# A change to a kernel

A Trainium2 kernel in raw Bass. Each change is traced through the code before it is run; then its result is given, and at the end why.

## The inputs

From the reference program:

~~~python
D_MODEL = 2048
BATCH = 1
SEQ = 256
DEPTH = 2
DEC_BATCH = 8
DEC_SEQ = 1
PAST_LEN = 2048
PAGE_SIZE = 128
N_A_LAYERS = DEPTH // 2
N_B_LAYERS = DEPTH - N_A_LAYERS
SSM_GROUP = 16
SSM_GROUPS = D_MODEL // SSM_GROUP
SSM_STATE = 64
DT_MIN = 0.001
DT_MAX = 0.1
N_HEADS = 16
HEAD_DIM = D_MODEL // N_HEADS
N_KV_HEADS = 4
GQA_REP = N_HEADS // N_KV_HEADS
CMP_BLOCK = 32
CMP_STRIDE = 16
CMP_PARTS = CMP_BLOCK // CMP_STRIDE
CMP_HIDDEN = HEAD_DIM
SLC_BLOCK = 64
N_SELECT = 16
WINDOW = 512
WIN_QBLOCK = 128
SLC_QBLOCK = 32
ROPE_THETA = 10000.0
ATTN_SCALE = HEAD_DIM ** -0.5
D_FF = -(-8 * D_MODEL // (3 * 256)) * 256
PLE_DIM = 256
NORM_EPS = 1e-6
NEG_INF = -1e30
FORCED_SCORE = 1e9
kernel_name = 'yoco_s5_nsa_decode_step'
~~~

## The kernel

This version passes the check below. Parts that the changes do not touch are left out, as marked.

~~~python
from contextlib import ExitStack
import concourse.bass as bass
import numpy as np
from concourse import mybir
F32, F32R, I32 = mybir.dt.float32, mybir.dt.float32r, mybir.dt.int32
ALU, ACT, AX = mybir.AluOpType, mybir.ActivationFunctionType, mybir.AxisListType
ds = bass.ds
P = 128
D, TP, TS, DEPTH = 2048, 256, 8, 2
T = TP + TS
KC = D // P
FF = 5632
# ... lines 13 to 15 left out
GRP, ST = 16, 64
NQ = 64
# ... lines 18 to 23 left out
MAGIC = 12582912.0
# ... lines 25 to 31 left out
RING = 4
# ... lines 33 to 35 left out
SLOT = UK * UN
def shape_constants():
# ... lines 38 to 51 left out
    out["iota"] = np.tile(np.arange(16, dtype=f), (P, 1))
    par = (np.arange(P) // GRP) % 2
    cm = np.zeros((P, 2, 2), f)
    cm[np.arange(P), 0, par], cm[np.arange(P), 1, par] = 1, -1
# ... lines 56 to 72 left out
class Sbuf:
    def __init__(self, nc, base):
        self.nc, self.at = nc, base
    def __call__(self, name, shape, dtype=F32, at=None):
# ... lines 77 to 81 left out
        assert where + size <= 229344, (name, where + size)
        return self.nc.alloc_sbuf_tensor_at(name, list(shape), dtype, offset=where)
def trunk_kernel(nc, io, out):
    sem_of = {}
    stack = ExitStack()
    def sem(name):
        if name not in sem_of:
            sem_of[name] = stack.enter_context(nc.semaphore(name))
        return sem_of[name]
    sb = Sbuf(nc, 16512)
# ... lines 92 to 98 left out
    WH = sb("w_head", [P, RING, SLOT], F32R)
    wl_at = sb.at
    WL = sb("w_rest", [P, RING, SLOT], F32R)
# ... lines 102 to 118 left out
    ONES = sb("ones", [P, P])
    IDENT = sb("ident", [P, P])
    ROPET = sb("ropet", [P, 2, T])
    EPSB = sb("eps_bias", [P, 8])
    PT = sb("page_table", [1, P], I32)
    region = sb.at
    NMIX, NFFN, NPLE, NKV_GAIN, NFIN = (0, 1), (2, 3), (4, 5), 6, 7
    ROWS_H, ROWS_L, rl_at = [None, None], [None, None], None
    NROW = P + 2
# ... lines 128 to 133 stand in the diff
    FIN = sb("ssm_last", [P, 2, NQ, 1 + TS])
    tail_at = sb.at
    W2V = sb("w2v", [P, P])
    GEL = sb("cmp_hidden", [P, 2 * P])
    CMPO = sb("cmp_out", [P, 2 * P])
    ROPC = sb("ropec", [P, 2, P])
# ... lines 140 to 145 stand in the diff
    BCT = sb("bc_t", [P, 2, 4, P])
    CMASK = sb("cmask", [P, 2, 2])
    IOTA = sb("iota16", [P, 16])
    gb_at = sb.at
    GB = sb("turned", [P, 2, 2, TP])
    M12 = sb("prod_pool", [P, 2, 2, TP])
    HNC = sb("normed_chunk", [P, 2, T])
    RTMP = sb("rope_tmp", [P, 2 * P], at=rt_at)
    ARGA = sb("turns_hi", [P, NQ, 16], at=ph_at)
    ARGB = sb("turns_lo", [P, NQ, 16], at=pl_at)
    XRI = sb("state_ri", [P, 2, 2, 2, T], at=hn_at)
    TAB = sb("sines", [P, 2, 2, 2, TP], at=zb_at)
# ... lines 158 to 164 stand in the diff
    VEC = sb("vec_nat", [P, 2, P], at=rl_at + 8192)
    AN = sb("a_nat", [NQ, 3, P], at=rl_at + 9216)
    LD = sb("logdt_nat", [NQ, 2], at=rl_at + 10752)
    S0 = sb("s0_nat", [P, 2, 4, P], at=rl_at + 10784)
    TAPS_FIRST = sb("taps_first", [P, RING, SLOT], at=xh_at)
# ... lines 170 to 175 stand in the diff
    KVT = sb("kv_t", [P, 6, G, T], at=region)
    QT = sb("q_t", [P, NH, T], at=region + 6 * 4 * T * 4)
    sb.at = att_at
    VNAT = sb("v_rows", [P, 2, 2, G * DH])
    KCP = sb("k_cmp_p", [P, 64])
# ... lines 181 to 195 left out
    sb.at = scratch
# ... lines 197 to 200 left out
    RTW = sb("new_scores", [P, 2, TS * G])
# ... lines 202 to 214 left out
    at = sb.at
    sb.at = 16512 + KC * T * 4
# ... lines 217 to 219 left out
    BD = sb("own_head", [P, TS * G])
# ... lines 221 to 230 left out
    assert sb.at <= xl_at + KC * T * 4
    YN = sb("y_rows", [P, 2, D], at=region)
    YS = sb("y_rows_s", [TS, D], at=region + 2 * D * 4)
    sb.at = at
    PSUM = stack.enter_context(nc.psum_tensor("psum", [P, 8, 512], F32))
# ... lines 236 to 276 left out
    raw_ready = [sem(f"raw_ready{k}") for k in range(RING)]
    units_used, head_done, rest_done = sem("units_used"), sem("head_done"), sem("rest_done")
    free_a, free_b = sem("free_a"), sem("free_b")
    x_done, sq_done, ssq_done = sem("x_done"), sem("sq_done"), sem("ssq_done")
    norm_sum, rt_done, rstd_done = sem("norm_sum"), sem("rt_done"), sem("rstd_done")
    hn_done, xh_done, xl_done = sem("hn_done"), sem("xh_done"), sem("xl_done")
    glu_sig, prod_done, hh_done, hl_done = (sem(n) for n in ("glu_sig", "prod_done", "hh_done", "hl_done"))
# ... lines 284 to 291 stand in the diff
    cmp_tp, cmp_head, cmp_rest, cmp_part, cmp_gelu, cmp_mm2, cmp_out, cmp_kept, rope_part = (
        sem(n) for n in ("cmp_tp", "cmp_head", "cmp_rest", "cmp_part", "cmp_gelu", "cmp_mm2", "cmp_out", "cmp_kept", "rope_part"))
    pool_t1, dve_ks, pool_fs, act_abs, act_tab = (sem(n) for n in ("pool_t1", "dve_ks", "pool_fs", "act_abs", "act_tab"))
    hn_chunk, pe_bu, pe_xs_first, pe_xs, act_x, pool_rot, dve_n, dve_g, dve_scan, pool_der, dve_n2, dve_h, pool_hs, pe_y, pool_fin = (
        sem(n) for n in ("hn_chunk", "pe_bu", "pe_xs_first", "pe_xs", "act_x", "pool_rot", "dve_n", "dve_g", "dve_scan", "pool_der", "dve_n2", "dve_h", "pool_hs", "pe_y", "pool_fin"))
    shift_stored = sem("shift_stored")
    y_sum, y_gelu, b_prod, arg_ready, stored = (sem(n) for n in ("y_sum", "y_gelu", "b_prod", "arg_ready", "stored"))
    def load_unit(sp, u, src, first=False):
        if not (u.known and u.n < RING) and not first:
            sp.wait_ge(rest_done, u.n - (RING - 1))
        sp.dma_start(RAW[:, u.slot, :].rearrange("p (k n) -> p k n", k=src.shape[1]), src).then_inc(raw_ready[u.slot], 16)
    def split_head(act, u):
        act.wait_ge(raw_ready[u.slot], 16 * u.turn)
        if not (u.known and u.n < TAP_UNITS + RING):
            act.wait_ge(units_used, u.n - (RING - 1) - TAP_UNITS)
        nc.scalar.activation(WH[:, u.slot, :], RAW[:, u.slot, :], ACT.Copy).then_inc(head_done, 1)
    def split_rest(dve, u):
        dve.wait_ge(head_done, u.n + 1)
        nc.vector.tensor_tensor(WL[:, u.slot, :], RAW[:, u.slot, :], WH[:, u.slot, :].bitcast(F32),
                                ALU.subtract).then_inc(rest_done, 1)
    def group_matmuls(pe, ph, i, c0, kunits, bank, heads, rests, ready):
        for ku in range(kunits):
            u = Unit(ph.base, ph.per, i, c0 + ku)
            pe.wait_ge(rest_done, u.n + 1)
            for kk in range(UK):
# ... lines 317 to 319 left out
                for n in range(4):
                    w = slice(kk * UN + n * P, kk * UN + (n + 1) * P)
                    o = PSUM[:, bank + n, 0:T]
                    nc.tensor.matmul(o, WH[:, u.slot, w], heads[:, k, :], start=k == 0, stop=False)
                    nc.tensor.matmul(o, WH[:, u.slot, w], rests[:, k, :], start=False, stop=False)
                    last = nc.tensor.matmul(o, WL[:, u.slot, w], heads[:, k, :], start=False,
                                            stop=k == UK * kunits - 1)
            last.then_inc(units_used, 1)
    NORMS = {"mix0": 0, "ffn0": 1, "ple0": 2, "kv": 3, "ffn1": 4, "ple1": 5, "fin": 6}
# ... lines 329 to 331 left out
    def norm_bank(name):
        return PSUM[:, SUM_BANK if name == "mix0" else 0, 0:T]
    def rms_pe(pe, name):
        k = NORMS[name]
        pe.wait_ge(free_a, by_name[NEXT_PHASE[name]].groups if name in NEXT_PHASE else ngr)
        for j in range(4):
            pe.wait_ge(ssq_done, 4 * (k - 1) + j + 1)
            last = nc.tensor.matmul(norm_bank(name), ONES[:, :], SSQ[:, j, :], start=j == 0, stop=j == 3)
        last.then_inc(norm_sum, 1)
    def rms_act(act, name):
        k = NORMS[name]
        nc.scalar.activation(EPSB[:, 3:4], EPSB[:, 0:1], ACT.Sqrt)
        act.wait_ge(norm_sum, k + 1)
        nc.scalar.activation(RT[:, :], norm_bank(name), ACT.Sqrt, scale=1.0 / D, bias=EPSB[:, 0:1]).then_inc(rt_done, 1)
    def rms_dve(dve, name):
        k = NORMS[name]
        dve.wait_ge(rt_done, k + 1)
        nc.vector.reciprocal(RSTD[:, :], RT[:, :]).then_inc(rstd_done, 1)
        dve.wait_ge(rstd_done, k + 1)
    def norm_act(act, name, used=None):
# ... lines 352 to 354 left out
        for c in range(KC):
            act.wait_ge(hn_done, n + c + 1)
            nc.scalar.activation(XH[:, c, :], HN[:, c % 4, :], ACT.Copy).then_inc(xh_done, 1)
    def norm_dve(dve, name, gain):
        m = XLS.get(name)
        def rest(c):
            dve.wait_ge(xh_done, m + c + 1)
            nc.vector.tensor_tensor(XL[:, c, :], HN[:, c % 4, :], XH[:, c, :].bitcast(F32),
                                    ALU.subtract).then_inc(xl_done, 1)
# ... lines 364 to 373 left out
    def square_act(act, k, chunks, done, count):
        act.wait_ge(done, count)
# ... lines 376 to 380 left out
    def weight(name, i, half):
        def cols(w, at, rows=None):
# ... lines 383 to 385 left out
        if name == "glu":
            return cols(io["ssm_w_glu"][0], i * UN + half * D)
# ... lines 388 to 418 left out
        def body(i, wait=True):
# ... lines 420 to 456 left out
    def start_sp(sp):
        sp.dma_start(IDENT[:, :], io["k_ident"]).then_inc(ld["const"], 16)
        for k, name in enumerate(("ssm_a_re", "ssm_a_im")):
            sp.dma_start(AN[:, k, :], io[name][0].rearrange("(q e) p -> q (e p)", e=2)).then_inc(ld["ssm"], 16)
        sp.dma_start(LD[:, :], io["ssm_log_dt"][0].rearrange("(q e) -> q e", e=2)).then_inc(ld["ssm"], 16)
        sp.dma_start(PT[:, :], io["page_table"].rearrange("(o b) n -> o (b n)", o=1)).then_inc(ld["pt"], 16)
        sp.dma_start(IOTA[:, :], io["k_iota"]).then_inc(ld["iota"], 16)
        for k, name in enumerate(("state_ssm_re", "state_ssm_im")):
            sp.dma_start(S0[:, k, :, :], io[name][0].rearrange("(k b) (q e) p -> (b q) k (e p)", b=2, e=2)).then_inc(ld["s0"], 16)
        sp.wait_ge(ld["pt"], 16)
    def start_pool_loads(pool):
        def rows(x, n):
            return x.rearrange("(c p) -> c p", p=P) if n == 1 else x.rearrange("l (c p) -> (l c) p", p=P)
        for name, at in (("norm_mix_g", 0), ("norm_ffn_g", 32), ("norm_ple_g", 64)):
            pool.dma_start(VEC[at:at + 32, 0, :], rows(io[name], 2)).then_inc(ld["vec"], 16)
        for name, at in (("norm_kv_g", 96), ("norm_final_g", 112)):
            pool.dma_start(VEC[at:at + 16, 0, :], rows(io[name], 1)).then_inc(ld["vec"], 16)
        for name, at, n in (("ssm_d", 0, 16), ("ssm_b_glu", 16, 32)):
            pool.dma_start(VEC[at:at + n, 1, :], rows(io[name], 2)).then_inc(ld["vec"], 16)
        for name, at in (("cmp_k_b1", 48), ("cmp_v_b1", 49)):
            pool.dma_start(VEC[at:at + 1, 1, :], io[name].rearrange("(a p) -> a p", a=1)).then_inc(ld["vec"], 16)
        pool.dma_start(CMASK[:, :, :], io["k_cmask"]).then_inc(ld["late"], 16)
        pool.dma_start(W2K[:, 0, :], io["cmp_k_w2"]).then_inc(ld["late"], 16)
        pool.dma_start(W2K[:, 1, 0:64], io["cmp_k_w2"][:, 64:128]).then_inc(ld["late"], 16)
        pool.dma_start(W2K[:, 1, 64:128], io["cmp_k_w2"][:, 0:64]).then_inc(ld["late"], 16)
        pool.dma_start(W2V[:, :], io["cmp_v_w2"]).then_inc(ld["late"], 16)
        pool.dma_start(ROPC[:, :, :], io["k_ropec"]).then_inc(ld["late"], 16)
        pool.dma_start(ROPET[:, :, :], io["k_ropet"]).then_inc(ld["late"], 16)
    SUM_BANK = 3
    def x_bank(c):
        return 4 + c % 3
    def start_pe(pe):
        def turn(bank, ins):
            for src, at in ins:
# ... lines 491 to 493 left out
        def x_job(c):
            if c % 4 == 0:
                pe.wait_ge(ld_x[c // 4], 32 if c == 0 else 16)
            if c >= 3:
                if c - 3 < X_BY_DVE:
                    pe.wait_ge(x_evac_dve, c - 2)
                else:
# ... lines 501 to 534 stand in the diff
        nc.vector.memset(EPSB[:, 1:2], -HALFPI).then_inc(ones_done, 1)
        nc.vector.memset(CMPO[:, :], 0.0)
        dve.wait_ge(ld["ssm"], L_SSM)
        nc.vector.tensor_copy(AN[:, 2, :].rearrange("q (e p) -> q e p", e=2),
                              LD[:, :].unsqueeze(2).to_broadcast([NQ, 2, ST])).then_inc(par_dve, 1)
        dve.wait_ge(tp_done, 1)
        nc.vector.tensor_copy(PR[:, 0:3, :], PSUM[:, 7, 0:3 * NQ].rearrange("p (k q) -> p k q", k=3)).then_inc(tp_evac, 1)
        for c in range(X_BY_DVE):
# ... lines 543 to 561 stand in the diff
            act.dma_start(XN[:, :, sl], io["x_prompt"][0].rearrange("(q p) d -> p q d", p=P)[:, :, sl]).then_inc(ld_x[q], 16)
            if q == 0:
                act.dma_start(XS[:, :], io["x_sample"].rearrange("b o d -> (b o) d")).then_inc(ld_x[0], 16)
        for u in range(RING):
            act.dma_start(TAPS_FIRST[:, u, :].rearrange("p (t h) -> p t h", h=P),
                          w1[0][8 * u:8 * u + 8].rearrange("t d h -> d t h")).then_inc(raw_ready[u], 16)
# ... lines 568 to 578 stand in the diff
        act.wait_ge(x_evac_dve, X_BY_DVE)
# ... lines 580 to 604 stand in the diff
        par_steps[0] += 1
        ins.then_inc(arg_ready, 1)
        dve.wait_ge(arg_ready, par_steps[0])
    def tt_par(dve, o, a, b, op):
        link_par(dve, nc.vector.tensor_tensor(o, a, b, op))
    def rounded_par(dve, o, a, tmp):
        link_par(dve, nc.vector.tensor_scalar(tmp, a, MAGIC, -MAGIC, ALU.add, ALU.add))
        tt_par(dve, o, a, tmp, ALU.subtract)
    def small(k):
        return PSF[:, k, :]
    def par(k):
        return PR[:, k, :]
    def turns_step_dve(dve):
        V, s, r = nc.vector, small, par
        dve.wait_ge(par_act, 1)
        V.tensor_tensor(s(0), r(3), r(0), ALU.mult).then_inc(par_dve, 1)
        tt_par(dve, s(1), r(3), r(1), ALU.mult)
        link_par(dve, V.tensor_scalar(s(2), s(1), INV2PI, MAGIC, ALU.mult, ALU.add))
        link_par(dve, V.tensor_scalar(s(2), s(2), -MAGIC, None, ALU.add))
        link_par(dve, V.scalar_tensor_tensor(out=s(3), in0=s(2), scalar=-TWOPI_A, in1=s(1), op0=ALU.mult, op1=ALU.add))
        link_par(dve, V.scalar_tensor_tensor(out=s(3), in0=s(2), scalar=-TWOPI_B, in1=s(3), op0=ALU.mult, op1=ALU.add))
        link_par(dve, V.tensor_scalar(s(4), s(3), INV2PI, None, ALU.mult))
        link_par(dve, V.tensor_scalar(s(4), s(4), 0.5, -0.5, ALU.min, ALU.max))
        link_par(dve, V.tensor_scalar(s(6), s(4), 0.25, None, ALU.add))
        link_par(dve, V.tensor_scalar(s(7), s(6), MAGIC, -MAGIC, ALU.add, ALU.add))
# ... lines 630 to 646 stand in the diff
            tt_par(dve, o, a, b, op)
        dve.wait_ge(par_act, 4)
        tt(r(7), r(4), r(6), ALU.mult)
        tt(r(8), r(4), r(5), ALU.mult)
        link_par(dve, V.tensor_scalar(s(1), r(7), -1.0, None, ALU.add))
        tt(s(2), r(0), r(0), ALU.mult)
        tt(s(3), r(1), r(1), ALU.mult)
        tt(s(2), s(2), s(3), ALU.add)
        link_par(dve, V.reciprocal(s(2), s(2)))
        tt(s(3), s(1), r(0), ALU.mult)
        tt(s(6), r(8), r(1), ALU.mult)
        tt(s(3), s(3), s(6), ALU.add)
        tt(r(9), s(3), s(2), ALU.mult)
        tt(s(3), r(8), r(0), ALU.mult)
# ... lines 661 to 666 stand in the diff
        tt(tmp[0], re, h_re, ALU.mult)
        tt(tmp[1], im, h_im, ALU.mult)
        tt(tmp[2], re, h_im, ALU.mult)
        tt(tmp[3], im, h_re, ALU.mult)
# ... lines 671 to 677 stand in the diff
    def carried_at(p, t, h):
        at = 2 * P + TS * (2 * t + h)
        return mm_bank(p + LEAD if p < NPAIR - 1 else NITEM - 1), slice(at, at + TS)
    def mm_bank(k):
        return 2 if k % 2 == 0 else 7
# ... lines 683 to 688 left out
        at = 32 * (2 * (p % 2) + t)
        return slice(at, at + 32)
    def head_rows(k, u, g):
        return ROWS_H[k % 2][:, :, g, 32 * u:32 * u + 32].rearrange("p s (q n) -> p s q n", n=8)
    def rest_rows(k, u, g):
        return ROWS_L[k % 2][:, :, g, 32 * u:32 * u + 32].rearrange("p s (q n) -> p s q n", n=8)
# ... lines 695 to 710 left out
    def load_next_taps(sp, at):
        for u in range(at, at + 2):
            if u >= 2:
                sp.wait_ge(rest_done, RING + u - 1)
            sp.dma_start(TAPS_NEXT[:, u % 2, :].rearrange("p (t h) -> p t h", h=P),
                         w1[1][8 * u:8 * u + 8].rearrange("t d h -> d t h")).then_inc(raw_ready[u], 16)
# ... lines 717 to 725 left out
    def stage1_sp(sp):
# ... lines 727 to 737 left out
        sp.dma_start(PN[:, :, :, :], io["p_prompt"].rearrange("l o (q p) d -> p l (o q) d", p=P)).then_inc(ld["p"], 16)
        sp.dma_start(PS_[:, :, :], io["p_sample"].rearrange("l b o d -> b l (o d)")).then_inc(ld["p"], 16)
    def turn_pages_pe(pe, k, lo, hi):
        if k >= NITEM:
            return
        for m in range(lo, hi):
            u, g, n = m // 2, m % 2, 8 * k + m
            if g == 0:
                pe.wait_ge(page_ready[u], 64 * (k + 1))
            if n >= 2:
                pe.wait_ge(cmp_rest, n - 1)
            for q in range(4):
                last = nc.tensor.transpose(PSUM[:, n % 2, q * P:(q + 1) * P], RAW[:, u, 256 * q + g * DH:256 * q + (g + 1) * DH], IDENT[:, :])
            last.then_inc(cmp_tp, 1)
    def taps_pe(pe, k, part):
# ... lines 753 to 760 left out
        if k % (2 * NKV) == 0:
            pe.wait_ge(rest_done, RING * (k // (2 * NKV)) + part + 1)
        o = PSUM[:, mm_bank(k), 0:2 * P]
        for t in range(8 * part, 8 * part + 8):
            w = slice(t % 8 * P, (t % 8 + 1) * P)
            sh = t // 16
            hi, lo = (r[k % 2][:, t % 16, :, sh:sh + P] for r in (ROWS_H, ROWS_L))
            nc.tensor.matmul(o, WH[:, part, w], hi, start=t == 0, stop=False)
            nc.tensor.matmul(o, WH[:, part, w], lo, start=False, stop=False)
            last = nc.tensor.matmul(o, WL[:, part, w], hi, start=False, stop=t == TAPS - 1)
        last.then_inc(cmp_part, 1)
    def second_pe(pe, k):
        if not 0 <= k < NITEM:
            return
        bank, at = second_at(k)
        pe.wait_ge(cmp_gelu, k + 1)
        if bank == SECOND_BANK:
            if k >= 1:
                pe.wait_ge(cmp_out, k)
            else:
                pe.wait_ge(ld["late"], L_LATE)
# ... lines 782 to 791 left out
    def turn_bc_pe(pe, c):
# ... lines 793 to 795 left out
        done = 2 * c - 1 + LEAD - 1
        if done >= 1:
            pe.wait_ge(cmp_out, done)
# ... lines 799 to 822 left out
    def carried_pe(pe, p, t, done):
# ... lines 824 to 831 left out
        last.then_inc(done, 1)
# ... lines 833 to 843 left out
                last = nc.tensor.matmul(PSUM[r, Y_BANK, 0:T], BCT[:, c % 2, 2 + h, r], XRI[:, p % 2, t, h, :], start=h == 0, stop=h == 1)
        last.then_inc(pe_y, 1)
    def stage1_pe(pe):
        for k in range(NITEM):
            p = k - LEAD
# ... lines 849 to 854 stand in the diff
            taps_pe(pe, k, 2)
            turn_pages_pe(pe, k + 1, 4, 6)
            if k == NITEM - 1:
                turn_embeds_pe(pe, DEPTH, 2 * DEPTH)
                second_pe(pe, k - 1)
# ... lines 860 to 862 left out
            turn_pages_pe(pe, k + 1, 6, 8)
# ... lines 864 to 870 left out
    def turn_embeds_pe(pe, lo, hi):
        pe.wait_ge(ld["p"], 32)
# ... lines 873 to 880 left out
    def heads_act(act, k, lo, hi):
        if k >= NITEM:
            return
        for m in range(lo, hi):
            n = 8 * k + m
            act.wait_ge(cmp_tp, n + 1)
            if m == 0 and k >= 2:
                act.wait_ge(cmp_part, 4 * (k - 1))
            nc.scalar.activation(head_rows(k, m // 2, m % 2), page_rows(n), ACT.Copy).then_inc(cmp_head, 1)
    def take_x_act(act, p):
# ... lines 891 to 896 left out
        nc.scalar.activation(XRI[:, p % 2, :, :, 0:TP], PSUM[:, BU_BANK:BU_BANK + 2, :].rearrange("p t (h n) -> p t h n", h=2), ACT.Copy)
        act.wait_ge(pe_xs, p + 1)
        bank, at = carried_at(p, 0, 0)
        nc.scalar.activation(XRI[:, p % 2, :, :, TP:T], PSUM[:, bank, at.start:at.start + 4 * TS].rearrange("p (t h n) -> p t h n", t=2, h=2),
                             ACT.Copy).then_inc(act_x, 1)
# ... lines 902 to 923 left out
    def keep_act(act, k):
# ... lines 925 to 930 left out
        else:
# ... lines 932 to 934 left out
            nc.scalar.activation(CMPO[0:NCMP, :], PSUM[0:NCMP, bank, at:at + 2 * P], ACT.Copy).then_inc(cmp_out, 1)
# ... lines 936 to 943 left out
    def take_bc_act(act, c):
# ... lines 945 to 949 left out
        nc.scalar.activation(BCT[:, c % 2, :, :], PSUM[:, SECOND_BANK, :].rearrange("p (k n) -> p k n", k=4), ACT.Copy).then_inc(bct_done, 1)
    def split_taps_act(act, u):
        act.wait_ge(raw_ready[u], 32)
        act.wait_ge(cmp_part, 4 * (2 * NKV - 1) + u + 1)
        nc.scalar.activation(WH[:, u, :], TAPS_NEXT[:, u % 2, :], ACT.Copy).then_inc(head_done, 1)
    def split_taps_dve(dve, u):
        dve.wait_ge(head_done, RING + u + 1)
        nc.vector.tensor_tensor(WL[:, u, :], TAPS_NEXT[:, u % 2, :], WH[:, u, :].bitcast(F32), ALU.subtract).then_inc(rest_done, 1)
# ... lines 958 to 960 left out
    def y_head_act(act, c):
        nc.scalar.activation(XL[:, c, :], YF[:, c, :], ACT.Copy).then_inc(xh_done, 1)
    def y_rest_dve(dve, c):
        dve.wait_ge(xh_done, c + 1)
        nc.vector.tensor_tensor(XH[:, c, :], YF[:, c, :], XL[:, c, :].bitcast(F32), ALU.subtract).then_inc(xl_done, 1)
    def stage1_act(act):
        for k in range(NITEM):
            p = k - LEAD
            boundary, final = k == 2 * NKV - 1, k == NITEM - 1
            heads_act(act, k + 1, 0, 2)
            keep_act(act, k - 2)
            if final:
                act.wait_ge(cmp_part, 4 * (NITEM - 1))
                act.wait_ge(y_gelu, KC - 2)
                for c in range(6):
                    y_head_act(act, c)
                first_units_act(act, 0)
# ... lines 978 to 983 stand in the diff
            if final:
                heads_embeds_act(act, 0, DEPTH)
                for c in range(6, 12):
                    y_head_act(act, c)
                first_units_act(act, 1)
            heads_act(act, k + 1, 4, 6)
# ... lines 990 to 999 left out
            heads_act(act, k + 1, 6, 8)
# ... lines 1001 to 1014 left out
    def heads_embeds_act(act, lo, hi):
        act.wait_ge(pool_t1, NPAIR)
        for j in range(lo, hi):
            n = 8 * NITEM + j
            act.wait_ge(cmp_tp, n + 1)
            nc.scalar.activation(PH[:, j // 2, j % 2, :], PSUM[:, n % 2, 0:T], ACT.Copy).then_inc(cmp_head, 1)
    def rests_dve(dve, k, lo, hi):
        if k >= NITEM:
            return
        for m in range(lo, hi):
            n = 8 * k + m
            dve.wait_ge(cmp_head, n + 1)
            nc.vector.tensor_tensor(rest_rows(k, m // 2, m % 2), page_rows(n), head_rows(k, m // 2, m % 2).bitcast(F32), ALU.subtract).then_inc(cmp_rest, 1)
    def rests_embeds_dve(dve, lo, hi):
        for j in range(lo, hi):
            n = 8 * NITEM + j
            dve.wait_ge(cmp_head, n + 1)
            nc.vector.tensor_tensor(PL[:, j // 2, j % 2, :], PSUM[:, n % 2, 0:T], PH[:, j // 2, j % 2, :].bitcast(F32), ALU.subtract).then_inc(cmp_rest, 1)
    def rotate_dve(dve, k):
# ... lines 1034 to 1036 left out
        sin, cos = (ROPC[:, j, :].unsqueeze(1).to_broadcast([P, 2, P]) for j in (1, 0))
# ... lines 1038 to 1045 left out
    def round_dve(dve, p):
# ... lines 1047 to 1049 left out
        nc.vector.tensor_scalar(TAB[:, p % 2, :, 1, :], TAB[:, p % 2, :, 0, :], MAGIC, -MAGIC, ALU.add, ALU.add).then_inc(dve_ks, 1)
    def sines(p, k):
        return TAB[:, p % 2, :, k, :].unsqueeze(2).to_broadcast([P, 2, 2, TP])
# ... lines 1053 to 1062 left out
    def joined_in_dve(dve, p):
# ... lines 1064 to 1067 left out
        nc.vector.tensor_tensor(GB[:, :, 0, :], M12[:, :, 1, :], GB[:, :, 0, :], ALU.subtract)
        nc.vector.tensor_tensor(GB[:, :, 1, :], M12[:, :, 0, :], GB[:, :, 1, :], ALU.add).then_inc(dve_g, 1)
    def scans_dve(dve, p):
# ... lines 1071 to 1073 left out
        for t in range(2):
            m = PR[:, 4, 2 * p + t:2 * p + t + 1].to_broadcast([P, TP])
# ... lines 1076 to 1084 left out
    def joined_out_dve(dve, p):
# ... lines 1086 to 1090 left out
        nc.vector.tensor_tensor(x[:, :, 0, :], M12[:, :, 1, :], x[:, :, 0, :], ALU.subtract)
# ... lines 1092 to 1106 left out
    def stage1_dve(dve):
        for k in range(NITEM):
            p = k - LEAD
            boundary, final = k == 2 * NKV - 1, k == NITEM - 1
            rotated_in_dve(dve, p)
            rotate_dve(dve, k - 2)
            if p >= 2 and p % 2 == 0:
                y_sum_dve(dve, p // 2 - 1)
            joined_in_dve(dve, p)
# ... lines 1116 to 1128 stand in the diff
            if final:
                rests_embeds_dve(dve, 0, DEPTH)
                for c in range(6, 12):
                    y_rest_dve(dve, c)
                first_units_dve(dve, 1)
            if p >= -1 and p % 2 == 1:
                chunk_dve(dve, p // 2 + 1)
            rests_dve(dve, k + 1, 4, 6)
# ... lines 1137 to 1144 left out
            rests_dve(dve, k + 1, 6, 8)
# ... lines 1146 to 1153 left out
    def turns_pool(pool, p):
# ... lines 1155 to 1160 left out
        a = ARGA[:, 2 * p:2 * p + 2, :].unsqueeze(3).to_broadcast(shape)
        b = ARGB[:, 2 * p:2 * p + 2, :].unsqueeze(2).to_broadcast(shape)
        nc.gpsimd.tensor_tensor(TAB[:, p % 2, :, 0, :].rearrange("p t (a b) -> p t a b", b=16), a, b, ALU.add).then_inc(pool_t1, 1)
    def parts_pool(pool, p):
# ... lines 1165 to 1169 left out
        nc.gpsimd.tensor_tensor(f, f, TAB[:, p % 2, :, 1, :], ALU.subtract).then_inc(pool_fs, 1)
    def last_states_pool(pool, p):
# ... lines 1172 to 1174 left out
        pool.wait_ge(pool_hs, p + 1)
        nc.gpsimd.tensor_tensor(FIN[:, :, 2 * p:2 * p + 2, :].rearrange("p k t b -> p t k b"), XRI[:, p % 2, :, :, TP - 1:T],
                                ONES[:, 0:4 * (1 + TS)].rearrange("p (t k b) -> p t k b", t=2, k=2), ALU.mult).then_inc(pool_fin, 1)
    def pad_bc_pool(pool, c):
        if c >= KC:
# ... lines 1180 to 1185 stand in the diff
        for k in range(2):
            Q.tensor_tensor(CPAD[:, k, :].rearrange("p (e s) -> p e s", e=2), CN_[:, k, :].unsqueeze(1).to_broadcast([P, 2, ST]),
                            CMASK[:, k, :].unsqueeze(2).to_broadcast([P, 2, ST]), ALU.mult)
        Q.tensor_tensor(BP[:, 0, :, :], cf[0], BN[:, 0, :, :], ALU.mult)
        Q.tensor_tensor(BP[:, 1, :, :], cf[1], BN[:, 1, :, :], ALU.mult)
        Q.tensor_tensor(BP[:, 2, :, :], cf[0], BN[:, 1, :, :], ALU.mult)
        Q.tensor_tensor(BP[:, 3, :, :], cf[1], BN[:, 0, :, :], ALU.mult).then_inc(b_prod, 1)
        pool.wait_ge(b_prod, c + 1)
        bp = BPAD[:, :, :].rearrange("p k (j e h) -> p k e j h", j=4, e=2)
        for e in range(2):
            r = slice(ST * e, ST * e + ST)
            Q.tensor_tensor(bp[r, 0, e], BP[r, 0], BP[r, 1], ALU.subtract)
            last = Q.tensor_tensor(bp[r, 1, e], BP[r, 2], BP[r, 3], ALU.add)
# ... lines 1199 to 1203 left out
        pool.wait_ge(act_x, p + 1)
        pool.wait_ge(act_tab, p + 1)
        if p >= 1:
            pool.wait_ge(dve_h, p)
        nc.gpsimd.tensor_tensor(M12[:, :, :, :], states_in(p), sines(p, 0), ALU.mult).then_inc(pool_rot, 1)
# ... lines 1209 to 1214 stand in the diff
        if not 0 <= p < NPAIR:
            return
# ... lines 1217 to 1223 stand in the diff
            p = k - LEAD
            rotated_in_pool(pool, p)
            carried_pool(pool, p)
            turns_pool(pool, p + 1)
            if p % 2 == 1:
# ... lines 1229 to 1234 left out
    HID_USES, at = {}, 1
# ... lines 1236 to 1286 left out
    def glu_dve(dve):
        ph = by_name["glu"]
        def bias(i, half):
            return GW[:, ds(4 * i + (16 + 16 * half), 4)].unsqueeze(2).to_broadcast([P, 4, T])
# ... lines 1291 to 1319 left out
    def gate_act(act, name, func, hidden):
# ... lines 1321 to 1324 left out
        def b(i):
            if hidden:
                act.wait_ge(free_b, ph.groups + i + 1)
                nc.scalar.activation(HH[:, ds(4 * i, 4), :], ZB[:, :, :], ACT.Copy).then_inc(hh_done, 1)
# ... lines 1329 to 1342 left out
    def hidden_pool(pool, name):
        ph = by_name[name]
        with pool.Fori(0, ph.steps) as i:
            pool.wait_ge(hh_done, HID_USES[name] + i)
            pool.wait_ge(free_b, ph.groups + i + 1)
            nc.gpsimd.tensor_tensor(HL[:, ds(4 * i, 4), :], ZB[:, :, :], HH[:, ds(4 * i, 4), :].bitcast(F32),
                                    ALU.subtract).then_inc(hl_done, 1)
# ... lines 1350 to 1367 left out
    def keep_groups_act(act, name, dst):
        def part(half, bank, free):
            return lambda i: nc.scalar.activation(dst(2 * i + half), bank, ACT.Copy).then_inc(free, 1)
        after_units(act, name, split_head, part(0, A4, free_a), part(1, B4, free_b))
    def keep_queries_act(act):
        def part(half, bank, free):
            def f(i):
                nc.scalar.activation(QT[:, 4 * (2 * i + half):4 * (2 * i + half) + 4, :], bank, ACT.Copy).then_inc(free, 1)
                if i == 0 and half == 0:
                    act.wait_ge(ld_gate, 32)
                    act.wait_ge(wg_zero, 1)
                    nc.scalar.activation(WGH[:, :, 0:48], WGR[:, :, :], ACT.Copy).then_inc(wg_head, 1)
            return f
        after_units(act, "q", split_head, part(0, A4, free_a), part(1, B4, free_b))
    def prepare_dve(dve):
# ... lines 1383 to 1386 left out
        def b(i):
            if i == 0:
                dve.wait_ge(wg_head, 1)
                V.tensor_tensor(WGL[:, :, 0:48], WGR[:, :, :], WGH[:, :, 0:48].bitcast(F32), ALU.subtract).then_inc(wg_split, 1)
# ... lines 1391 to 1406 left out
    def ffn_act(act, l):
        rms_act(act, f"ffn{l}")
# ... lines 1409 to 1412 left out
        rms_act(act, f"ple{l}")
        norm_act(act, f"ple{l}")
        gate_act(act, f"ple{l}", ACT.Sigmoid, False)
    def ffn_dve(dve, l):
        rms_dve(dve, f"ffn{l}")
# ... lines 1418 to 1421 left out
        rms_dve(dve, f"ple{l}")
# ... lines 1423 to 1427 left out
    class Steps:
        def __init__(self, name, steps):
            self.sem, self.steps, self.made = sem(name), steps, 0
        def made_by(self, ins, step):
            assert self.steps[self.made] == step, (step, self.steps[self.made])
            self.made += 1
            ins.then_inc(self.sem, 1)
        def wait(self, eng, step):
            eng.wait_ge(self.sem, self.steps.index(step) + 1)
    fs_tp, fs_used = sem("fs_tp"), sem("fs_used")
# ... lines 1438 to 1440 left out
    def states_pe(pe, lo, hi):
# ... lines 1442 to 1445 left out
        for j in range(lo, hi):
            if j >= 4:
                pe.wait_ge(fs_used, j - 3)
            for m in range(4 * j, min(4 * j + 4, n)):
                k, b = divmod(m, 1 + TS)
                last = nc.tensor.transpose(PSUM[0:NQ, fs_bank(j), (m % 4) * P:(m % 4 + 1) * P], FIN[:, k, :, b], IDENT[:, :])
            last.then_inc(fs_tp, 1)
    def states_dve(dve, lo, hi):
        for j in range(lo, hi):
            m = min(4, 2 * (1 + TS) - 4 * j)
            dve.wait_ge(fs_tp, j + 1)
            V.tensor_copy(OUTS[:, 4 * j:4 * j + m, :], PSUM[0:NQ, fs_bank(j), 0:m * P].rearrange("q (b s) -> q b s", s=P)).then_inc(fs_used, 1)
# ... lines 1458 to 1475 left out
    att_ready = [sem(f"att_ready{k}") for k in range(RING)]
    att_used = sem("att_used")
    ld_gate, ld_masks, ld_taps, ld_kc, ld_vc, gates_moved = (
        sem(n) for n in ("ld_gate", "ld_masks", "ld_taps", "ld_kc", "ld_vc", "gates_moved"))
    rows_stored = sem("rows_stored")
# ... lines 1481 to 1521 left out
    at_const, wg_zero, wg_head, wg_split, gates_done, gate_sig = (
        sem(n) for n in ("at_const", "wg_zero", "wg_head", "wg_split", "gates_done", "gate_sig"))
    raw_done, turned_done, part_done = sem("raw_done"), sem("turned_done"), sem("part_done")
    sw_done, sw_used, rope_cos, rope_done, new_done = (sem(n) for n in ("sw_done", "sw_used", "rope_cos", "rope_done", "new_done"))
    nt_done, nt_used, nat_stored = sem("nt_done"), sem("nt_used"), sem("nat_stored")
# ... lines 1527 to 1576 left out
    def rope_dve(dve, j):
        dst = ROPED[j]
        cos, sin = (ROPET[:, k, 0:TP].unsqueeze(1).to_broadcast([P, 4, TP]) for k in range(2))
# ... lines 1580 to 1674 left out
    def prompt_values_act(act):
        pc_pe.wait(act, "v second")
        pc_act.made_by(nc.scalar.activation(VCP[0:NCMPP, :, :].rearrange("p g d -> p (g d)"), PSUM[0:NCMPP, SIDE[1], :], ACT.Copy), "v rows")
# ... lines 1678 to 1685 left out
    sc_done, sc_used, mx_done, nm_done, ex_done, vis_done, rs_done, rc_done, fg_done, pr_done = (
        sem("ap_" + n) for n in ("scores", "scores_used", "max", "negmax", "exp", "visible", "sum", "recip", "factor", "probs"))
    pt_done, pt_taken, pv_done, po_used = (sem("ap_" + n) for n in ("t_done", "t_taken", "pv", "out_used"))
# ... lines 1689 to 1732 left out
    def prompt_mask_dve(dve, k):
# ... lines 1734 to 1742 left out
        V.tensor_tensor(s, score_view(k), mask.unsqueeze(1).to_broadcast([P, HREP, n]), ALU.add).then_inc(sc_used, 1)
# ... lines 1744 to 1747 left out
    def prompt_probs_dve(dve, k):
# ... lines 1749 to 1751 left out
        at = 16 * (k % 2)
        dve.wait_ge(ex_done, 4 * k + 4)
        if br == 0:
            vis = CMPV[:, 2 + qt, :].unsqueeze(1).to_broadcast([P, HREP, n])
# ... lines 1756 to 1766 left out
        V.tensor_tensor(s, s, SM[:, at + 12:at + 16].unsqueeze(2).to_broadcast([P, HREP, n]), ALU.mult).then_inc(pr_done, 1)
# ... lines 1768 to 1780 left out
    def prompt_take_act(act, k):
# ... lines 1782 to 1786 left out
        nc.scalar.activation(PTP[0:w, k % 2, 0:m, :], PSUM[0:w, PROBS_BANK:PROBS_BANK + m, :], ACT.Copy).then_inc(pt_taken, 1)
    kt_taken = [sem(f"kt_taken{k}") for k in range(2)]
    ks_done, q_ready, sc_taken = sem("ks_done"), sem("q_ready"), sem("sc_taken")
    vo_taken = [sem(f"vo_taken{k}") for k in range(2)]
    sp_pe = Steps("sp_pe", ["cmp scores", "new scores", "cmp turned", "block scores", "block sums", "cmp gated turned",
# ... lines 1792 to 1795 left out
    sp_dve = Steps("sp_dve", ["cmp negmax", "new taken", "cmp probs", "sums taken", "cmp gated", "win negmax", "win probs",
                              "win kept", "slc negmax", "slc probs", "new probs", "new kept", "new added",
                              "slc kept 1", "slc kept 3", "out"])
    ch_dve = sem("ch_dve")
# ... lines 1800 to 1802 left out
    CMP_BANK, NEW_BANK, ACC_BANK = SIDE[0], SIDE[1], SIDE[0]
    def link_dve(dve, ins):
        chain[0] += 1
        ins.then_inc(ch_dve, 1)
# ... lines 1807 to 1831 left out
    def take_keys(eng, u, e):
# ... lines 1833 to 1838 left out
        else:
            nc.scalar.activation(KT[:, k, :], PSUM[:, k, :], ACT.Copy).then_inc(kt_taken[1], 1)
# ... lines 1841 to 1868 left out
    def beside_keys_pe(pe, u):
# ... lines 1870 to 1879 left out
        if u == 5:
            sp_act.wait(pe, "block scores kept")
            sp_pe.made_by(nc.tensor.matmul(PSUM[:, CMP_BANK, 288:318], SAME[:, :], DM[:, 32:62], start=True, stop=True), "block sums")
# ... lines 1883 to 2006 left out
    def attention_act(act):
# ... lines 2008 to 2021 left out
        A(VO[:, 1, :], PSUM[:, ACC_BANK + 1, :], ACT.Copy).then_inc(vo_taken[1], 1)
# ... lines 2023 to 2045 left out
    def beside_keys_dve(dve, u):
        one = DM[:, 32:62].unsqueeze(2).to_broadcast([P, 30, 30])
        other = DM[:, 32:62].unsqueeze(1).to_broadcast([P, 30, 30])
        link = lambda ins: link_dve(dve, ins)
# ... lines 2050 to 2056 left out
        if u == 6:
            sp_pe.wait(dve, "block sums")
            sp_dve.made_by(V.tensor_copy(DM[:, 32:62], PSUM[:, CMP_BANK, 288:318]), "sums taken")
            sp_dve.wait(dve, "sums taken")
# ... lines 2061 to 2098 left out
    def beside_values_dve(dve, v):
        k, stage = divmod(v, 3)
        link = lambda ins: link_dve(dve, ins)
# ... lines 2102 to 2130 left out
    def attention_dve(dve):
        link = lambda ins: link_dve(dve, ins)
# ... lines 2133 to 2139 left out
        for k in range(2):
            ins = V.tensor_tensor(RTW[:, k, :], PSUM[:, NEW_BANK, 32 * k:32 * k + 32], BD[:, :], ALU.mult)
# ... lines 2142 to 2194 left out
    def out_heads_act(act):
# ... lines 2196 to 2199 left out
        for c in range(KC):
            if c in (4, 8):
                split_head(act, Unit(ph.base, ph.per, 0, 1 + c // 4))
            nc.scalar.activation(XH[:, c, :], QT[:, c, :], ACT.Copy).then_inc(xh_done, 1)
    def out_rests_dve(dve):
# ... lines 2205 to 2208 left out
        for c in range(KC):
# ... lines 2210 to 2212 left out
            V.tensor_tensor(XL[:, c, :], QT[:, c, :], XH[:, c, :].bitcast(F32), ALU.subtract).then_inc(xl_done, 1)
    fin_tp, fin_used = sem("fin_tp"), sem("fin_used")
# ... lines 2215 to 2356 left out
~~~

## The check

Each version is built for the chip and then run in the instruction-level simulator with its race detector on. The run must end, and the outputs must be finite and agree with the reference within bounds. A version can fail by a data race, a semaphore race, a deadlock, NaN or inf, wrong values, a read of memory that it has not written, or a refusal by the build. The simulator fills memory that was never written with NaN and refuses most reads of bytes that still belong to an earlier tile.

## Change 1, to the kernel above

~~~diff
--- before.py
+++ after.py
@@ -128,6 +128,7 @@
     ROWS_H[0] = sb("rows_head0", [P, TAPS // 2, 2, NROW], F32R)
     rl_at = sb.at
     ROWS_L[1] = sb("rows_rest1", [P, TAPS // 2, 2, NROW], F32R)
+    rh1_at = sb.at
     ROWS_H[1] = sb("rows_head1", [P, TAPS // 2, 2, NROW], F32R)
     ROWS_L[0] = sb("rows_rest0", [P, TAPS // 2, 2, NROW], F32R, at=xl_at)
     W2K = sb("w2k", [P, 2, P])
@@ -140,6 +141,7 @@
     PR = sb("ssm_par", [P, 11, NQ])
     BN = sb("b_raw", [P, 2, 4, GRP])
     CN_ = sb("c_raw", [P, 2, ST])
+    bp_at = sb.at
     BP = sb("b_prod", [P, 4, 4, GRP])
     BPAD = sb("b_pad", [P, 2, P])
     CPAD = sb("c_pad", [P, 2, P])
@@ -158,7 +160,7 @@
     YF = sb("y_full", [P, KC, T], at=xh_at)
     TAPS_NEXT = sb("taps_next", [P, 2, SLOT], at=xh_at + 8 * T * 4)
     OUTS = sb("states_out", [NQ, 2 * (1 + TS), P], at=tail_at)
-    XN = sb("x_nat", [P, 2, D], at=region)
+    XN = sb("x_nat", [P, 2, D], at=rh1_at)
     PN = sb("p_nat", [P, DEPTH, 2, PLE], at=region)
     PS_ = sb("p_nat_s", [TS, DEPTH, PLE], at=region + 4096)
     XS = sb("x_nat_s", [TS, D], at=rl_at)
@@ -170,6 +172,7 @@
     SQ = sb("squares", [P, KC, T], at=hn_at)
     PSF = sb("par_small", [P, 8, NQ], at=gb_at)
     PTMP = sb("par_tmp", [P, 2, NQ * 16], at=gb_at + 8 * NQ * 4)
+    POOLS = sb("par_pool", [P, 4, NQ], at=bp_at)
     HH = sb("hid_head", [P, FC1, T], F32R, at=region)
     HL = sb("hid_rest", [P, FC1, T], F32R, at=region + FC1 * T * 4)
     att_at = region + 6 * 4 * T * 4 + KC * T * 4
@@ -284,8 +287,8 @@
     tp_done, tp_evac = sem("tp_done"), sem("tp_evac")
     ld = {n: sem("ld_" + n) for n in ("const", "vec", "pt", "iota", "ssm", "s0", "p", "late")}
     ld_x = [sem(f"ld_x{k}") for k in range(4)]
-    x_turned, x_evac_dve, x_evac_act, sq_first, ones_done, rows_padded = (
-        sem(n) for n in ("x_turned", "x_evac_dve", "x_evac_act", "sq_first", "ones_done", "rows_padded"))
+    x_turned, x_evac_dve, x_evac_act, sq_first, ones_done, rows_padded, turns_ready = (
+        sem(n) for n in ("x_turned", "x_evac_dve", "x_evac_act", "sq_first", "ones_done", "rows_padded", "turns_ready"))
     par_act, par_dve = sem("par_act"), sem("par_dve")
     page_ready = [sem(f"page_ready{k}") for k in range(RING)]
     bc_loaded, bc_ready, bct_tp, bct_done = (sem(n) for n in ("bc_loaded", "bc_ready", "bct_tp", "bct_done"))
@@ -501,34 +504,34 @@
                     pe.wait_ge(x_evac_act, c - 2 - X_BY_DVE)
             sl = slice(c * P, (c + 1) * P)
             turn(x_bank(c), [(XN[:, 0, sl], 0), (XN[:, 1, sl], P), (XS[:, sl], 2 * P)]).then_inc(x_turned, 1)
-        def sums(g):
-            pe.wait_ge(sq_first, g + 1)
-            for c in range(4 * g, 4 * g + 4):
-                last = nc.tensor.matmul(PSUM[:, SUM_BANK, 0:T], ONES[:, :], SQ[:, c, :], start=c == 0, stop=c == KC - 1)
-            if g == 3:
-                last.then_inc(norm_sum, 1)
         pe.wait_ge(ld["const"], 16)
         pe.wait_ge(par_dve, 1)
         turn(7, [(AN[:, k, :], k * NQ) for k in range(3)]).then_inc(tp_done, 1)
         for c in range(X_BY_DVE):
             x_job(c)
+        turn_pages_pe(pe, 0, 0, 2)
         pe.wait_ge(ld["s0"], 32)
         for k in range(2):
             if k:
                 pe.wait_ge(tp_evac, 1)
             turn(2 + 5 * k, [(S0[:, k, m, :], m * P) for m in range(4)]).then_inc(tp_done, 1)
+        turn_pages_pe(pe, 0, 2, 4)
         for c in range(X_BY_DVE, KC):
             x_job(c)
-        pe.wait_ge(ones_done, 1)
-        for g in range(4):
-            sums(g)
-            turn_pages_pe(pe, 0, 2 * g, 2 * g + 2)
+        turn_pages_pe(pe, 0, 4, 8)
         pe.wait_ge(ld["vec"], L_VEC)
         pe.wait_ge(x_evac_act, KC - X_BY_DVE)
         turn(4, [(VEC[:, 0, :], 0)])
         turn(5, [(VEC[0:50, 1, :], 0)]).then_inc(tp_done, 1)
         pe.wait_ge(tp_evac, 3)
         pe.wait_ge(rows_padded, 2)
+    def square_sums_pe(pe):
+        pe.wait_ge(ones_done, 1)
+        for c in range(KC):
+            if c % 4 == 0:
+                pe.wait_ge(sq_first, c // 4 + 1)
+            last = nc.tensor.matmul(PSUM[:, SUM_BANK, 0:T], ONES[:, :], SQ[:, c, :], start=c == 0, stop=c == KC - 1)
+        last.then_inc(norm_sum, 1)
     def start_dve(dve):
         nc.vector.memset(ONES[:, :], 1.0)
         nc.vector.memset(EPSB[:, 0:1], EPS)
@@ -543,19 +546,24 @@
             dve.wait_ge(x_turned, c + 1)
             nc.vector.tensor_copy(X[:, c, :], PSUM[:, x_bank(c), 0:T]).then_inc(x_evac_dve, 1)
         turns_step_dve(dve)
+        first_rest_dve(dve, 0)
+        rests_dve(dve, 0, 0, 2)
         for k in range(2):
             dve.wait_ge(tp_done, k + 2)
             nc.vector.tensor_copy(FIN[:, k, :, 1:1 + TS].rearrange("p q b -> p b q"),
                                   PSUM[:, 2 + 5 * k, :].rearrange("p (b q) -> p b q", q=NQ)).then_inc(tp_evac, 1)
-        rests_dve(dve, 0, 0, 4)
-        turns_low_dve(dve)
+        first_rest_dve(dve, 1)
+        rests_dve(dve, 0, 2, 4)
+        first_rest_dve(dve, 2)
         rests_dve(dve, 0, 4, 6)
-        turns_high_dve(dve)
+        first_rest_dve(dve, 3)
         rests_dve(dve, 0, 6, 8)
         dve.wait_ge(tp_done, 4)
         nc.vector.tensor_copy(GV[:, :], PSUM[:, 4, 0:P])
         nc.vector.tensor_copy(GW[:, :], PSUM[:, 5, 0:50]).then_inc(tp_evac, 1)
-        rms_dve(dve, "mix0")
+    def first_rest_dve(dve, u):
+        dve.wait_ge(head_done, u + 1)
+        nc.vector.tensor_tensor(WL[:, u, :], TAPS_FIRST[:, u, :], WH[:, u, :].bitcast(F32), ALU.subtract).then_inc(rest_done, 1)
     def start_act(act):
         for q in range(4):
             sl = slice(q * 512, (q + 1) * 512)
@@ -568,11 +576,19 @@
             if u == 1:
                 act.wait_ge(tp_evac, 1)
                 nc.scalar.activation(PR[:, 3, :], PR[:, 2, :], ACT.Exp).then_inc(par_act, 1)
+        def first_head(u):
+            act.wait_ge(raw_ready[u], 16)
+            nc.scalar.activation(WH[:, u, :], TAPS_FIRST[:, u, :], ACT.Copy).then_inc(head_done, 1)
+            heads_act(act, 0, 2 * u, 2 * u + 2)
+        first_head(0)
         act.wait_ge(par_dve, 2)
         nc.scalar.activation(PR[:, 4, :], PSF[:, 0, :], ACT.Exp).then_inc(par_act, 1)
+        first_head(1)
         for c in range(X_BY_DVE, KC):
             act.wait_ge(x_turned, c + 1)
             nc.scalar.activation(X[:, c, :], PSUM[:, x_bank(c), 0:T], ACT.Copy).then_inc(x_evac_act, 1)
+        first_head(2)
+        first_head(3)
         act.wait_ge(par_dve, 3)
         nc.scalar.activation(PR[:, 5, :], PSF[:, 4, :], ACT.Sin, scale=TWOPI_IN).then_inc(par_act, 1)
         nc.scalar.activation(PR[:, 6, :], PSF[:, 5, :], ACT.Sin, scale=TWOPI_IN).then_inc(par_act, 1)
@@ -580,25 +596,17 @@
         act.wait_ge(x_evac_act, KC - X_BY_DVE)
         for g in range(4):
             nc.scalar.activation(SQ[:, 4 * g:4 * g + 4, :], X[:, 4 * g:4 * g + 4, :], ACT.Square).then_inc(sq_first, 1)
-        for u in range(RING):
-            act.wait_ge(raw_ready[u], 16)
-            nc.scalar.activation(WH[:, u, :], TAPS_FIRST[:, u, :], ACT.Copy).then_inc(head_done, 1)
-            heads_act(act, 0, 2 * u, 2 * u + 2)
-        rms_act(act, "mix0")
     def start_pool(pool):
-        for r in (ROWS_L[0], ROWS_H[1]):
+        for r in (ROWS_L[0], ROWS_H[0]):
             nc.gpsimd.memset(r[:, :, :, P:NROW].bitcast(F32), 0.0)
         nc.gpsimd.memset(BPAD[:, :, :], 0.0).then_inc(rows_padded, 1)
         pool.wait_ge(rows_padded, 1)
-        for u in range(RING):
-            pool.wait_ge(head_done, u + 1)
-            nc.gpsimd.tensor_tensor(WL[:, u, :], TAPS_FIRST[:, u, :], WH[:, u, :].bitcast(F32), ALU.subtract).then_inc(rest_done, 1)
-            pool.wait_ge(rest_done, u + 1)
         pool.wait_ge(x_turned, KC)
         pool.wait_ge(tp_done, 4)
-        nc.gpsimd.memset(ROWS_H[0][:, :, :, P:NROW].bitcast(F32), 0.0)
+        nc.gpsimd.memset(ROWS_H[1][:, :, :, P:NROW].bitcast(F32), 0.0)
         nc.gpsimd.memset(ROWS_L[1][:, :, :, P:NROW].bitcast(F32), 0.0).then_inc(rows_padded, 1)
         pool.wait_ge(rows_padded, 2)
+        turns_parts_pool(pool)
     X_BY_DVE = 8
     par_steps = [0]
     def link_par(dve, ins):
@@ -630,17 +638,27 @@
         V.tensor_tensor(s(5), s(6), s(7), ALU.subtract).then_inc(par_dve, 1)
     def par_tmp(k):
         return PTMP[:, k, :].rearrange("p (q b) -> p q b", b=16)
-    def turns_low_dve(dve):
+    def turns_parts_pool(pool):
+        Q, done = nc.gpsimd, [0]
+        def link(ins):
+            done[0] += 1
+            ins.then_inc(turns_ready, 1)
+            pool.wait_ge(turns_ready, done[0])
         it = IOTA[:, :].unsqueeze(1).to_broadcast([P, NQ, 16])
-        dve.wait_ge(ld["iota"], 16)
-        tt_par(dve, par_tmp(0), small(4).unsqueeze(2).to_broadcast([P, NQ, 16]), it, ALU.mult)
-        rounded_par(dve, ARGB[:, :, :], par_tmp(0), par_tmp(1))
-    def turns_high_dve(dve):
-        it = IOTA[:, :].unsqueeze(1).to_broadcast([P, NQ, 16])
-        link_par(dve, nc.vector.tensor_scalar(small(6), small(4), 16.0, None, ALU.mult))
-        rounded_par(dve, small(1), small(6), small(7))
-        tt_par(dve, par_tmp(0), small(1).unsqueeze(2).to_broadcast([P, NQ, 16]), it, ALU.mult)
-        rounded_par(dve, ARGA[:, :, :], par_tmp(0), par_tmp(1))
+        wide = lambda a: a.unsqueeze(2).to_broadcast([P, NQ, 16])
+        def rounded(o, a, tmp):
+            link(Q.tensor_scalar(tmp, a, MAGIC, -MAGIC, ALU.add, ALU.add))
+            link(Q.tensor_tensor(o, a, tmp, ALU.subtract))
+        pool.wait_ge(par_dve, 3)
+        pool.wait_ge(ld["iota"], 16)
+        link(Q.tensor_tensor(par_tmp(0), wide(small(4)), it, ALU.mult))
+        rounded(ARGB[:, :, :], par_tmp(0), par_tmp(1))
+        link(Q.tensor_scalar(POOLS[:, 0, :], small(4), 16.0, None, ALU.mult))
+        rounded(POOLS[:, 1, :], POOLS[:, 0, :], POOLS[:, 2, :])
+        link(Q.tensor_tensor(par_tmp(0), wide(POOLS[:, 1, :]), it, ALU.mult))
+        rounded(ARGA[:, :, :], par_tmp(0), par_tmp(1))
+        assert done[0] == N_TURNS, done[0]
+    N_TURNS = 9
     def coefficients_dve(dve):
         V, s, r = nc.vector, small, par
         def tt(o, a, b, op):
@@ -661,6 +679,11 @@
         tt(s(6), s(1), r(1), ALU.mult)
         tt(s(3), s(3), s(6), ALU.subtract)
         tt(r(10), s(3), s(2), ALU.mult)
+    def carried_dve(dve):
+        r = par
+        def tt(o, a, b, op):
+            tt_par(dve, o, a, b, op)
+        dve.wait_ge(turns_ready, N_TURNS)
         re, im = (r(k).unsqueeze(2).to_broadcast([P, NQ, TS]) for k in (7, 8))
         tmp = [PTMP[:, k // 2, k % 2 * NQ * TS:(k % 2 + 1) * NQ * TS].rearrange("p (q b) -> p q b", b=TS) for k in range(4)]
         h_re, h_im = FIN[:, 0, :, 1:1 + TS], FIN[:, 1, :, 1:1 + TS]
@@ -671,7 +694,7 @@
         tt(h_re, tmp[0], tmp[1], ALU.subtract)
         tt(h_im, tmp[2], tmp[3], ALU.add)
         assert par_steps[0] == N_PAR, par_steps[0]
-    N_PAR = 39
+    N_PAR, N_COEF = 30, 24
     NPAIR, NITEM = NQ // 2, 4 * NKV
     LEAD = 1
     BU_BANK, Y_BANK, SECOND_BANK = 4, 6, 3
@@ -849,6 +872,8 @@
             taps_pe(pe, k, 0)
             turn_pages_pe(pe, k + 1, 0, 2)
             taps_pe(pe, k, 1)
+            if k == 0:
+                square_sums_pe(pe)
             turn_pages_pe(pe, k + 1, 2, 4)
             if k == NITEM - 1:
                 turn_embeds_pe(pe, 0, DEPTH)
@@ -978,6 +1003,8 @@
             heads_act(act, k + 1, 2, 4)
             if boundary:
                 split_taps_act(act, 0)
+            if k == 0:
+                rms_act(act, "mix0")
             tables_act(act, p + 1)
             if k % 2 == 0:
                 shift_act(act, *item(k)[0:2])
@@ -1116,13 +1143,17 @@
             rests_dve(dve, k + 1, 0, 2)
             if k == 0:
                 coefficients_dve(dve)
+                rests_dve(dve, k + 1, 2, 4)
+                carried_dve(dve)
+                rms_dve(dve, "mix0")
             round_dve(dve, p + 1)
             if final:
                 for c in range(6):
                     y_rest_dve(dve, c)
                 first_units_dve(dve, 0)
             scans_dve(dve, p)
-            rests_dve(dve, k + 1, 2, 4)
+            if k:
+                rests_dve(dve, k + 1, 2, 4)
             if boundary:
                 split_taps_dve(dve, 0)
             rotated_out_dve(dve, p)
@@ -1180,6 +1211,7 @@
             return
         Q = nc.gpsimd
         pool.wait_ge(bc_loaded, 64 * c + 64)
+        pool.wait_ge(arg_ready, N_COEF)
         cf = [PR[:, k, 4 * c:4 * c + 4].unsqueeze(2).to_broadcast([P, 4, GRP]) for k in (9, 10)]
         if c >= 1:
             pool.wait_ge(bct_tp, c)
@@ -1209,6 +1241,7 @@
     def carried_pool(pool, p):
         if not 0 <= p < NPAIR:
             return
+        pool.wait_ge(arg_ready, N_PAR)
         xs = XRI[:, p % 2, :, :, TP:T]
         nc.gpsimd.tensor_tensor(xs, FIN[:, :, 2 * p:2 * p + 2, 1:1 + TS].rearrange("p k t b -> p t k b"), xs, ALU.add).then_inc(pool_hs, 1)
     def rotated_out_pool(pool, p):
@@ -1217,7 +1250,6 @@
         pool.wait_ge(dve_scan, p + 1)
         nc.gpsimd.tensor_tensor(M12[:, :, :, :], GB[:, :, :, :], sines(p, 0), ALU.mult).then_inc(pool_der, 1)
     def stage1_pool(pool):
-        pool.wait_ge(arg_ready, N_PAR)
         pool.wait_ge(norm_sum, 1)
         pool.wait_ge(ld["late"], L_LATE)
         for k in range(LEAD - 1, NITEM + LEAD):
~~~

### Trace

1. Hunks in order.
 - `rh1_at`, `bp_at`: address names. `XN` moves from `region` (`ROWS_H[0]`) to `ROWS_H[1]`.
 - `POOLS` lies over `BP`. `turns_ready` is a new semaphore.
 - `start_pe`: page turns (banks 0, 1) spread among the x jobs; the square sums (bank 3) become `square_sums_pe`.
 - `start_dve`: takes the four `WL` subtractions from Pool; the turns and `rms_dve` leave.
 - `start_act`: heads come earlier; `rms_act` leaves.
 - `start_pool`: pad memsets swap `ROWS_H[0]` and `ROWS_H[1]`; `turns_parts_pool` is added.
 - `carried_dve` is split off; `N_PAR, N_COEF = 30, 24`.
 - Stage 1, k = 0: PE sums, ACT `rms_act`, DVE coefficients, carried and `rms_dve`.
 - Pool: `pad_bc_pool` waits `N_COEF`, `carried_pool` waits `N_PAR`; the entry wait on `N_PAR` goes.

2. Does `XN` fit, and who reuses its bytes? It takes 2·2048·4 = 16384 bytes; `ROWS_H[1]` has 16·2·130·4 = 16640. The memset of `ROWS_H[1][..., P:NROW]` follows `pool.wait_ge(x_turned, KC)`, so PE has finished reading. `heads_act(act, 1, 0, 2)` waits `cmp_tp` 9, which PE posts after all x jobs; the Trainium skill's TensorE page states that matmuls complete in program order. `ROWS_H[0]` is now free for item 0, and its early memset touches only columns 128 and 129, which the heads (columns 0 to 127) do not write. Closed.

3. Counts. `turns_step_dve` links 9 times. `coefficients_dve` adds 15 (r7, r8, s1, s2, s3, s2, reciprocal, s3, s6, s3, r9, s3, s6, s3, r10): 24 = `N_COEF`. `carried_dve` adds 6: 30 = `N_PAR`. Pool's turns: 1+2+1+2+1+2 = 9 = `N_TURNS`. `par_dve` still reaches 3. All agree.

4. Scratch overlap: may Pool's turns meet DVE's coefficients in `PSF`? Pool reads only `small(4)`; the coefficients write s(1), s(2), s(3), s(6). Pool's private scratch is `POOLS`, 1024 bytes over `BP`'s 1024, whose later writer is Pool itself after linked waits. `PTMP` is used by Pool, then by `carried_dve` after `turns_ready` 9. The chunk and joined writers of `GB` and `HNC` on DVE follow that wait. `ARGA` and `ARGB` are written and read by Pool, with semaphore links between. All operands are SBUF, legal for GPSIMD. Closed.

5. Start-up deadlock? PE turns pages n = 0, 1 after x job 7, which needs `x_evac_dve` 6. ACT `first_head(0)` then gets `cmp_tp` 2; DVE `first_rest_dve(0)` and two rests give `cmp_rest` 2. PE n = 3 needs `cmp_rest` 2. ACT `first_head(1)` needs `cmp_tp` 4, posted before x job 8. X jobs 11 to 15 need ACT evacuations, which follow `first_head(1)`. Page n = 7 needs `cmp_rest` 6, from the rests of pages 4 and 5. `tp_done` 4 then releases DVE's last evacuation and Pool's `rows_padded` 2. It ends.

6. Stage 1, k = 0. PE posts `norm_sum` before `cmp_tp` 11 and 12, so ACT's `heads_act(act, 1, 2, 4)` and then `rms_act` proceed. `rms_dve` waits `rt_done`, and `carried_dve` waits for Pool, which waits on nothing later on DVE. `SQ` lies at `hn_at` under `XRI`; Pool still waits `norm_sum` 1 before the loop, so its first table write follows the reads of `SQ`. No cycle.

7. `WL` and `TAPS_FIRST`: DVE waits `head_done` u+1, writes `WL`, increments `rest_done`; `taps_pe` waits `rest_done`. One incrementing engine replaces another, so no mixed increments arise.

8. Bank 3. `SUM_BANK = 3`, and `norm_bank("mix0")` reads it on ACT in `rms_act`. `take_bc_act` reads `PSUM[:, SECOND_BANK, :]`, and `SECOND_BANK` is 3 as well, so `turn_bc_pe(pe, 0)` writes bank 3. Is ACT's Sqrt finished before that write? For c = 0, `done = 2 * c - 1 + LEAD - 1` is -1, so the `cmp_out` wait is skipped; the pads reach PE from Pool. Before the change Pool's stage began with `arg_ready, N_PAR`, reached only after `rms_dve` in `start_dve` had waited `rt_done`. That chain ordered the read before the write.

9. After the change Pool's `pad_bc_pool(0)` waits `arg_ready, N_COEF` and `norm_sum` 1. DVE reaches 24 in `coefficients_dve`, before `carried_dve` and `rms_dve`. So neither wait implies `rt_done`. `norm_sum` says the sums are written, not that ACT has read them.

10. Can PE's own waits close it? `turn_pages_pe(pe, 1, 4, 6)` needs `cmp_rest` 12 at most: `rests_dve(dve, k + 1, 2, 4)`, now placed ahead of `rms_dve`, and ACT heads up to 12, which precede `rms_act`. Neither covers the Sqrt. `turn_pages_pe(pe, 1, 6, 8)` at n = 14 needs `cmp_rest` 13, which DVE posts after `rms_dve`; from there the read is ordered. The verdict hangs on whether `turn_bc_pe(pe, 0)` stands before or after that call. The call site is in left-out lines, either the three between page turns (4, 6) and (6, 8) or those after.

11. What the printed lines say of it: ACT's left-out block between heads (4, 6) and (6, 8), and DVE's `chunk_dve` at odd p just ahead of rests (4, 6), are where the chunk's work sits. A turn in the earlier PE block would leave a TensorE write and a ScalarE read on bank 3 with no printed wait between them. The Trainium skill's PSUM page says two such accesses to one bank and quadrant collide without arbitration.

12. Weighing: counts, space, scratch and waits for progress all hold. An ordering whose printed chain the change removes, without a printed replacement, is `rt_done` before the first B/C turn into bank 3. It is a possible fault that depends on an unseen call position. The forecast leans to a data race on PSUM bank 3, with a pass close behind if the turn follows the last page turns.

Verdict before the run: it fails with a data race (chance of passing: 48 in 100).

### Result

The version passed the check.

## Why change 1 passed

A near version failed with a data race:

~~~text
RaceCondition: Single-core race (core 0)
WRITE(rows_head0_70) without proper synchronization with prior op READ(x_nat_100) which is PE instruction #52, but this WRITE is only synchronized with PE instructions through #47.
Prior Instruction I-9376 :  PE Matmult wait:S[x_evac_dve]>=6 out=[dt.float32@psum_set+3072:[[4096, 128], [1, 128]]] in=[dt.float32@ident_66_set:[[128, 128], [1, 128]], dt.float32@x_nat_100_set+1024:[[4096, 128], [1, 128]]] start_tensor_calc=True stop_tensor_calc=True is_transpose=True tile_size=(128, 128) tile_position=(0, 0) 
[cut]
~~~

From that version to this one:

~~~diff
--- before.py
+++ after.py
@@ -129,4 +129,5 @@
     rl_at = sb.at
     ROWS_L[1] = sb("rows_rest1", [P, TAPS // 2, 2, NROW], F32R)
+    rh1_at = sb.at
     ROWS_H[1] = sb("rows_head1", [P, TAPS // 2, 2, NROW], F32R)
     ROWS_L[0] = sb("rows_rest0", [P, TAPS // 2, 2, NROW], F32R, at=xl_at)
@@ -160,5 +161,5 @@
     TAPS_NEXT = sb("taps_next", [P, 2, SLOT], at=xh_at + 8 * T * 4)
     OUTS = sb("states_out", [NQ, 2 * (1 + TS), P], at=tail_at)
-    XN = sb("x_nat", [P, 2, D], at=region)
+    XN = sb("x_nat", [P, 2, D], at=rh1_at)
     PN = sb("p_nat", [P, DEPTH, 2, PLE], at=region)
     PS_ = sb("p_nat_s", [TS, DEPTH, PLE], at=region + 4096)
@@ -597,5 +598,5 @@
             nc.scalar.activation(SQ[:, 4 * g:4 * g + 4, :], X[:, 4 * g:4 * g + 4, :], ACT.Square).then_inc(sq_first, 1)
     def start_pool(pool):
-        for r in (ROWS_L[0], ROWS_H[1]):
+        for r in (ROWS_L[0], ROWS_H[0]):
             nc.gpsimd.memset(r[:, :, :, P:NROW].bitcast(F32), 0.0)
         nc.gpsimd.memset(BPAD[:, :, :], 0.0).then_inc(rows_padded, 1)
@@ -603,5 +604,5 @@
         pool.wait_ge(x_turned, KC)
         pool.wait_ge(tp_done, 4)
-        nc.gpsimd.memset(ROWS_H[0][:, :, :, P:NROW].bitcast(F32), 0.0)
+        nc.gpsimd.memset(ROWS_H[1][:, :, :, P:NROW].bitcast(F32), 0.0)
         nc.gpsimd.memset(ROWS_L[1][:, :, :, P:NROW].bitcast(F32), 0.0).then_inc(rows_padded, 1)
         pool.wait_ge(rows_padded, 2)
~~~

The risky place is `heads_act(act, 0, 2 * u, 2 * u + 2)`, which now runs inside `first_head(u)` while PE is still reading `XN`. Each head waits only for its own page, `act.wait_ge(cmp_tp, n + 1)`, not for `x_turned`.

In the near version `XN` stood at `region`, the bytes of `ROWS_H[0]`, which item 0's heads fill. The message names that pair: a write of rows_head0 against PE's read of x_nat, with `S[x_evac_dve]>=6`, which is x job 8. Counting PE transposes, 3 + 24 + 8 + 8 + 8 = 51 come before job 8, so its first is #52. #47 ends page n = 2, so the write is likely the head at m = 2, after `cmp_tp` 3.

`XN = sb("x_nat", [P, 2, D], at=rh1_at)` removes the overlap. `ROWS_H[1]` is first filled by item 1's heads, from `cmp_tp` 9, which PE posts after every x job; its pad memset stands behind `pool.wait_ge(x_turned, KC)`. The early memset moves to `ROWS_H[0]`. `XN` needs 16384 of 16640 bytes. Before the change all page turns followed the x jobs on PE, which protected `region`. The rule comes from the code and the message; PE's order is on the skill's TensorE page.

On a chip. No chip run of this version is shown, and a pass in the simulator leaves that open.

The trace in hindsight. The forecast was wrong. Step 2 had already closed the move that the near version shows to matter. Steps 8 to 12 then built a race on PSUM bank 3 from a call site that is not printed: "The verdict hangs on whether `turn_bc_pe(pe, 0)` stands before or after that call." Step 11 assumed an earlier place from where `chunk_dve` sits. The printed code gave a closing order for the later place, as step 10 itself found: page n = 14 needs `cmp_rest` 13, which DVE posts after `rms_dve` has waited `rt_done`. An unprinted position should not have outweighed that. The passing run reported no such race; which unseen line orders it is not shown.

Step 5 miscounts: job 7 waits `x_evac_dve` 5, and 6 belongs to job 8, as the message prints. Step 6 speaks of a table write over `SQ`, which the printed lines neither bear out nor refute: `SQ` takes 16·264·4 = 16896 bytes from `hn_at`, `XRI` takes the first 8448 of them, and whether the rest reaches `TAB` at `zb_at` stands in left-out lines.

To carry over. When a copy is moved earlier among jobs that still read a staging buffer, check whether its destination shares bytes with that buffer, and whether its wait counts the staging reads or only its own input.
